# A change to a kernel

A Trainium2 kernel in raw Bass. Each change is traced through the code before it is run; then its result is given, and at the end why.

## The inputs

From the reference program:

~~~python
D_MODEL = 1024
BATCH = 1
SEQ = 512
DEPTH = 2
MLA_HEADS = 8
MLA_NOPE_DIM = 128
MLA_ROPE_DIM = 64
MLA_V_DIM = 128
MLA_Q_RANK = 384
MLA_KV_RANK = 256
ROPE_THETA = 10000.0
SWA_Q_HEADS = 16
SWA_KV_HEADS = 4
SWA_HEAD_DIM = 64
WINDOW = 128
REL_BUCKETS = 32
REL_MAX_DIST = 128
D_FF = 4 * D_MODEL
BLOCK = 128
LN_EPS = 1e-5
RMS_EPS = 1e-6
DEPTH_2 = 1
CHUNK = 64
Q_BLOCK = 128
EPS = 1e-6
MLSTM_HEADS = 4
MLSTM_HD = D_MODEL // MLSTM_HEADS
MLSTM_W = MLSTM_HEADS * MLSTM_HD
CONV_K = 4
DIFF_HEADS = 8
DIFF_HD = D_MODEL // (2 * DIFF_HEADS)
DIFF_W = DIFF_HEADS * 2 * DIFF_HD
RET_HEADS = 4
RET_HD = D_MODEL // RET_HEADS
RET_W = RET_HEADS * RET_HD
FFN_HIDDEN = -(-8 * D_MODEL // (3 * 256)) * 256
IN_SIZES = (MLSTM_W, MLSTM_W, MLSTM_W, MLSTM_W, MLSTM_HEADS, MLSTM_HEADS,
            DIFF_W, DIFF_W, DIFF_W,
            RET_W, RET_W, RET_W, RET_W,
            3 * D_MODEL)
N_IN = sum(IN_SIZES)
_drawn_inputs = setup_inputs
def setup_inputs(seed=0):
    out = dict(first_inputs(seed))
    for name, value in second_inputs(seed + 1).items():
        if name != "x":
            out[name + "_2"] = value
    return out
def setup_inputs(seed=0):
    import zlib
    import numpy as np
    out = dict(_drawn_inputs(seed))
    spreads = {}
    factors = {'mla_g_q': 8.0,
     'mla_g_kv': 8.0,
     'swa_sinks': 8.0,
     'rel_bias': 2.801,
     'diff_lambda_2': 4.661}
    for name, (base, spread) in spreads.items():
        noise = np.random.default_rng([zlib.crc32(name.encode()), seed]).standard_normal(out[name].shape)
        drawn = base * np.exp(spread * noise) if base else spread * noise
        out[name] = __import__('jax').numpy.asarray(drawn.astype(out[name].dtype))
    for name, factor in factors.items():
        out[name] = (out[name] * factor).astype(out[name].dtype)
    return out
~~~

## The kernel

This version passes the check below. Parts that the changes do not touch are left out, as marked.

~~~python
import numpy as np
from contextlib import ExitStack
P = 128
S = 512
T = S // P
D = 1024
KD = D // P
CH = 2048
MLA_HEADS, NOPE, ROPE, VDIM, QR, KVR = 8, 128, 64, 128, 384, 256
SWA_KV, SWA_DH, WINDOW, BUCKETS = 4, 64, 128, 32
SWA_G = 4
D_FF = 4 * D
FFN = 2816
FT = FFN // P
ALPHA = 4 ** 0.25
LN_EPS, RMS_EPS = 1e-5, 1e-6
MLA_SCALE = (NOPE + ROPE) ** -0.5
BIG = float(2.0 ** 100)
DIFF_SCALE = 64 ** -0.5
# ... lines 20 to 26 stand in the diff
    ("swa", 6, 9, 4, 32, 1, 5),
    ("ot", 0, 1, 2, 2, 0, 0),
# ... lines 29 to 43 left out
BASE, _at = {}, [0] * 6
for _name, *_n in PLAN:
    BASE[_name] = tuple(_at)
    _at = [a + b for a, b in zip(_at, _n)]
CHUNKS = _at[0]
def constants():
    f = np.float32
    i, j = np.arange(P)[:, None], np.arange(P)[None, :]
    half = ROPE // 2
# ... lines 53 to 92 left out
    def then(self, engine, instruction):
        self.k += 1
        instruction.then_inc(self.sem, 1)
        engine.wait_ge(self.sem, self.value())
def build(nc, a, out):
# ... lines 98 to 101 left out
    ds = bass.ds
    ctx = ExitStack()
    def sb(name, shape, dt=F32):
        return ctx.enter_context(nc.sbuf_tensor(name, shape, dt))
    def sem(name):
        return ctx.enter_context(nc.semaphore(name))
    X = sb("X", [P, T, D])
    Y = sb("Y", [P, T, D])
    XH, XL = sb("XH", [P, KD, S], F32R), sb("XL", [P, KD, S], F32R)
    YH, YL = sb("YH", [P, KD, S], F32R), sb("YL", [P, KD, S], F32R)
    RAW = [sb(f"RAW{s}", [P, CH]) for s in range(2)]
    WH = [sb(f"WH{s}", [P, CH], F32R) for s in range(2)]
    WL = [sb(f"WL{s}", [P, CH], F32R) for s in range(2)]
    GB = sb("GB", [P, 2, D])
    ident, identR = sb("ident", [P, P]), sb("identR", [P, P], F32R)
# ... lines 117 to 119 left out
    vec = sb("vec", [P, 112])
# ... lines 121 to 124 left out
    A = [ctx.enter_context(nc.psum_tensor(f"A{t}", [P, S], F32)) for t in range(4)]
    B = [ctx.enter_context(nc.psum_tensor(f"B{m}", [P, S], F32)) for m in range(2)]
    C = [ctx.enter_context(nc.psum_tensor(f"C{m}", [P, S], F32)) for m in range(2)]
    def cut(at, *shape):
        n = int(np.prod(shape))
        assert at + n <= 10240
        v = ar[:, at:at + n]
        if len(shape) == 2:
            v = v.rearrange("p (a b) -> p a b", a=shape[0])
        if len(shape) == 3:
            v = v.rearrange("p (a b c) -> p a b c", a=shape[0], b=shape[1])
        return v
    def grid(t, k, n, at=0):
        return t[:, at:at + k * n].rearrange("p (k n) -> p k n", k=k)
    def f32(ap):
        return ap.bitcast(F32)
    def tok(t):
        return slice(t * P, (t + 1) * P)
    def ln_b(n):
        return 8 * n
    NG0, NG2, GQ, GKV, SUBLN, CONV = 24, 32, 40, 43, 45, 48
# ... lines 146 to 148 left out
    hi_ready, lo_ready = sem("hi_ready"), sem("lo_ready")
    chunk_done = sem("chunk_done")
    tok_done = sem("tok_done")
    feat_done = sem("feat_done")
    a_free = [sem(f"a_free{t}") for t in range(4)]
    b_free = [sem(f"b_free{m}") for m in range(2)]
    c_free = [sem(f"c_free{m}") for m in range(2)]
# ... lines 156 to 162 left out
    def s_(name):
        if name not in stage_sems:
            stage_sems[name] = sem(name)
        return stage_sems[name]
# ... lines 167 to 175 left out
    def mlp_tile(name, n):
        return (0 if name == "mlp0" else 32) + n
# ... lines 178 to 187 stand in the diff
            return B[t], b_free[t], rb // 2 + 2, 3
        u = n0 + t - 2
        return C[u % 2], c_free[u % 2], u // 2, 2
    def head_out(name, m):
        u = BASE[name][3] + 2 + m
# ... lines 193 to 199 stand in the diff
    def eight_banks(a, b, c):
        four = [(A[t], a_free[t], a) for t in range(4)]
        rest = [(B[m], b_free[m], b // 2) for m in range(2)] + [(C[m], c_free[m], (c + 1 - m) // 2) for m in range(2)]
        return four + rest
    def banks_of(name):
        _, ra, rb, n0, _, _ = BASE[name]
# ... lines 206 to 208 left out
        _, ra, _, n0, _, _ = BASE[phase]
# ... lines 210 to 218 left out
    def wait_tok(e, t, g, c):
        if t < 3:
            e.wait_ge(tok_done, 3 * g + t + 1)
        else:
            e.wait_ge(chunk_done, c + 1)
    def wait_feat(e, m, f, c):
        if m == 0:
            e.wait_ge(feat_done, f + 1)
        else:
            e.wait_ge(chunk_done, c + 1)
# ... lines 229 to 242 stand in the diff
    G_I, G_F, G_T, G_L = cut(0, S), cut(512, S), cut(1024, S), cut(1536, S)
    G_B, G_U, G_EM, G_0, G_M = cut(2048, S), cut(2560, S), cut(3072, S), cut(3584, S), cut(9232, S)
    L_Q, L_K, L_V, L_A = cut(0, 2, S), cut(1024, 2, S), cut(2048, T, 258), cut(3080, T, S)
# ... lines 246 to 251 left out
    DIFF_STEPS, HEADS = 32, 8
# ... lines 253 to 257 left out
    W_MAX, W_NEG, W_SUM, W_ES, W_DEN, W_INV, NEGSINK, LAM = 100, 108, 116, 124, 132, 140, 148, 164
    NEGHALF, EPSILON, LN_EPSILON = 168, 172, 248
    U_COL, EM_COL, H_DEN, H_INV, H_SS, H_R, SLOPE = 192, 208, 224, 228, 232, 236, 240
    def stat(at, n=1):
        return st[:, at:at + n]
# ... lines 263 to 265 left out
    def _(sp):
# ... lines 267 to 278 left out
        def load_tokens(c0, w, halves=2):
# ... lines 280 to 291 left out
        w_in = rows(a["mla_w_in"][0])
        for kh in range(2):
            load_x(2 * kh)
# ... lines 295 to 306 stand in the diff
        w_uk = a["mla_w_uk"][0].rearrange("(k p) h v -> p k (h v)", p=P)
# ... lines 308 to 320 stand in the diff
        load_mlp(BASE["mlp0"][0], a["mlp_w_up"][0], a["mlp_w_down"][0])
        c0, w_kv, w_q = BASE["swa"][0], rows(a["kv_w_shared"]), rows(a["swa_w_q"][0])
        for j, src in enumerate((w_kv[:, :, 0:256], w_q[:, :, 0:256], w_kv[:, :, 256:512],
# ... lines 324 to 328 left out
        OFF = dict(mq=0, mk=D, mv=2 * D, mo=3 * D, gate_if=4 * D, dq=4 * D + 8, dk=5 * D + 8, dv=6 * D + 8,
                   rq=7 * D + 8, rk=8 * D + 8, rv=9 * D + 8, rg=10 * D + 8, gates=11 * D + 8)
        c0 = BASE["if"][0]
# ... lines 332 to 343 left out
        def load_mix(c0, n, w_o):
            for h in range(2):
                for kh in range(2):
                    c = c0 + 4 * h + kh
                    at = OFF["gates"] + n * D + 512 * h
# ... lines 349 to 357 left out
        c0 = BASE["diff"][0]
# ... lines 359 to 363 left out
        for n in range(2):
            c, at = c0 + HEADS + n, OFF["gates"] + D + 256 * n
            load(c, slot(c), (grid(RAW[slot(c)], 8, 256), w[:, :, at:at + 256]))
        c0, w_o = BASE["mix2"][0], rows(a["w_diff_out_2"][0])
        for n, (src, at) in enumerate(((w_o, 0), (w, OFF["gates"] + D + 512), (w_o, 512))):
# ... lines 369 to 372 left out
        c0, w_up, w_down = BASE["ffn"][0], rows(a["w_ffn_in_2"][0]), rows(a["w_ffn_out_2"][0])
# ... lines 374 to 392 left out
    def _(pe):
        def mm(dst, l, r, first, last):
            return nc.tensor.matmul(dst, l, r, start=first, stop=last)
        def mm3(dst, lh, ll, rh, rl, first, last):
            mm(dst, lh, rh, first, False)
            mm(dst, lh, rl, False, False)
            return mm(dst, ll, rh, False, last)
        def tokens(c, s, xh, xl, k0, nk, n, rnd, first=True, last=True, ready=None):
            pe.wait_ge(lo_ready, c + 1)
            wh, wl = grid(WH[s], nk, n), grid(WL[s], nk, n)
            for t in range(T):
                if first:
                    pe.wait_ge(a_free[t], rnd)
                for j in range(nk):
                    k = k0 + j
                    if ready and t == 0:
                        ready(k)
                    m = mm3(A[t][:, 0:n], xh[:, k, tok(t)], xl[:, k, tok(t)], wh[:, j, :], wl[:, j, :],
                            first and j == 0, last and j == nk - 1)
                if t == T - 1:
                    m.then_inc(chunk_done, 1)
                elif last:
                    m.then_inc(tok_done, 1)
        def tokens_half(c0, h, r0, xh, xl, ready=None):
            for kh in range(2):
                c = c0 + 2 * h + kh
                tokens(c, slot(c), xh, xl, 4 * kh, 4, 512, r0 + h, kh == 0, kh == 1, ready)
        def tokens_full(c0, r0, xh, xl, ready=None):
# ... lines 421 to 450 left out
        def features_edge(c, use, name, done, apart=P):
# ... lines 452 to 485 left out
        def features(c, s, xh, xl, use):
            pe.wait_ge(lo_ready, c + 1)
            wh, wl = grid(WH[s], KD, 256), grid(WL[s], KD, 256)
# ... lines 489 to 499 left out
        def transposed_tiles(name, src, done):
# ... lines 501 to 503 left out
            for t, k in order:
                bank, free, n = banks[k]
# ... lines 506 to 519 left out
        transposed_tiles("xt", X, lambda t: (x_in[t], 16))
# ... lines 521 to 530 stand in the diff
                for j in range(4):
# ... lines 532 to 594 stand in the diff
                mm(A[banks[h]][:, 0:n], M_QN[z][:, h, tok(q)], M_KN[z][:, h, 0:n], True, False)
                mm(A[banks[h]][:, n - P:n], identR[:], causalR[:], False, False)
            for h in range(2):
                rows = slice(64 * h, 64 * h + 64)
                mm(A[banks[h]][:, 0:n], M_QR[z][rows, tok(q)], M_KR[rows, 0:n], False, True).then_inc(s_("pair_s"), 1)
        def pair_weights(j):
            q = j % T
            for h in range(2):
                u = n0 + 2 * j + h
                pe.wait_ge(c_free[u % 2], u // 2)
                pe.wait_ge(s_("pair_p"), 2 * j + h + 1)
                for k in range(q + 1):
                    r = nc.tensor.transpose(C[u % 2][:, tok(k)], M_P[j % 2][:, h, tok(k)], ident[:])
                r.then_inc(s_("pair_t"), 1)
# ... lines 609 to 615 stand in the diff
                pe.wait_ge(c_free[u % 2], u // 2 + 1)
# ... lines 617 to 623 stand in the diff
            for u in (2 * x, 2 * x + 1):
                pair_unit(1, u)
        for j in range(PAIR_STEPS):
# ... lines 627 to 645 stand in the diff
            def down(i, h):
# ... lines 647 to 665 left out
        c0, ra, rb, n0, _, _ = BASE["swa"]
# ... lines 667 to 670 left out
        def query_part(p):
            g, m, half = 1 + p // 4, p // 2 % 2, p % 2
            c = c0 + 2 + g
            wh, wl = grid(WH[slot(c)], KD, 256), grid(WL[slot(c)], KD, 256)
# ... lines 675 to 684 left out
        def block_scores(j):
            g, n, bank = j // T, j % T, 2 * (j % 2)
# ... lines 687 to 741 left out
        c0, _, rb, n0, _, _ = BASE["if"]
# ... lines 743 to 778 left out
        c0, ra, rb, n0, _, _ = BASE["ml"]
# ... lines 780 to 818 left out
        c0, ra, rb, n0, _, _ = BASE["ret"]
# ... lines 820 to 835 left out
        c0, ra, rb, n0, _, _ = BASE["diff"]
# ... lines 837 to 928 left out
        c0, ra, _, n0, _, _ = BASE["mix2"]
# ... lines 930 to 935 left out
        for kh in range(2):
            tokens(c0 + 2 + kh, slot(c0 + 2 + kh), XH, XL, 4 * kh, 4, 512, ra + 1, kh == 0, kh == 1)
        for kh in range(2):
# ... lines 939 to 944 left out
        c, ra, rb, _, _, _ = BASE["ffn"]
        use, done = rb // 2, 0
        for n, tiles in enumerate((8, 8, 6)):
# ... lines 948 to 954 left out
            for h in range(2 if n < 2 else 1):
                for kh in range(2):
                    nk = min(4, tiles - 4 * kh)
# ... lines 958 to 961 left out
        for t, kh in ((0, 0), (1, 0), (0, 1), (1, 1), (2, 0), (2, 1), (3, 0), (3, 1)):
            nk = (4, 2)[kh]
            wh, wl = grid(WH[slot(c + kh)], nk, 512), grid(WL[slot(c + kh)], nk, 512)
# ... lines 965 to 976 left out
    def _(act):
        def split(c, per=0, i=0, more=None):
            if c >= CHUNKS:
                return
            s = slot(c)
            act.wait_ge(raw_in[s], 16 * (c // 2 + 1) + i * (16 * (per // 2)))
            if more is not None:
                act.wait_ge(raw_more[s], more)
            if c >= 2:
                act.wait_ge(chunk_done, c - 1 + i * per)
            n = columns(c)
            nc.scalar.activation(WH[s][:, 0:n], RAW[s][:, 0:n], ACT.Copy).then_inc(hi_ready, 1)
        def copy(dst, src, scale=1.0):
            return nc.scalar.activation(dst, src, ACT.Copy, scale=scale)
        def hi_transposed(name, dst):
            for k, (bank, _, _) in enumerate(banks_of(name)):
                act.wait_ge(turned, turn(name, k + 1))
                copy(dst[:, k, :], bank[:]).then_inc(turned_hi, 1)
        def hi_half(name, half, pairs, g=None, b=None):
            for p in pairs:
                act.wait_ge(turned, turn(name, 4 * half + p + 1))
                bank = edge_bank(name, half, p)[0]
# ... lines 999 to 1006 left out
        copy(identR[:], ident[:]).then_inc(masks_done, 1)
# ... lines 1008 to 1014 stand in the diff
                wait(t)
                nc.scalar.activation(C_N[:, t, at:at + width], A[t][:, 0:width], ACT.Square, scale=width ** -0.5,
                                     accum_out=stat(SS + 4 * n + t)).then_inc(s_("in_ss"), 1)
            for t in range(T):
                act.wait_ge(s_("in_r"), 4 * n + t + 1)
# ... lines 1020 to 1044 stand in the diff
            for h in range(2):
                if j >= 2:
# ... lines 1047 to 1050 left out
        def pair_weights(j):
            u, n = n0 + 2 * j, (j % T + 1) * P
            act.wait_ge(s_("pair_t"), 2 * j + 1)
            copy(M_PT[:, 0, 0:n], C[u % 2][:, 0:n]).then_inc(c_free[u % 2], 1)
        def pair_hi(j):
            i, q = j // T, j % T
            act.wait_ge(s_("pair_o"), j + 1)
# ... lines 1058 to 1082 stand in the diff
                split(c + 1)
        def deviation(name, t):
            act.wait_ge(norm_stats, norm(name, t + 1))
            nc.scalar.activation(stat(RS + t), stat(MV + 2 * t + 1), ACT.Sqrt, bias=stat(LN_EPSILON)).then_inc(norm_root, 1)
        def scaled(name, t):
            act.wait_ge(norm_inverse, norm(name, t + 1))
            copy(Y[:, t, :], Y[:, t, :], stat(RS + t)).then_inc(norm_scaled, 1)
# ... lines 1090 to 1125 left out
        c0, _, _, _, g0, f0 = BASE["swa"]
# ... lines 1127 to 1194 left out
        nc.scalar.activation(G_L, G_T, ACT.Exp, scale=-1.0).then_inc(s_("if_e"), 1)
# ... lines 1196 to 1198 left out
        c0, ra, rb, n0, g0, f0 = BASE["ml"]
        def head_rms(name, i, inv):
            for t in range(T):
                bank, free, n, per = head_bank(name, t)
# ... lines 1203 to 1205 left out
                else:
                    act.wait_ge(s_(name + "_o"), T * i + t + 1)
                    copy(L_H[:, t, :], bank[:, 0:256]).then_inc(free, 1)
# ... lines 1209 to 1211 left out
        def head_hi(name, i):
            for m in range(2):
                act.wait_ge(s_(name + "_t"), 2 * i + m + 1)
                copy(YH[:, ds(i * 2 + m, 1), :].rearrange("p a n -> p (a n)"), head_out(name, m)[0][:]).then_inc(s_(name + "_hi"), 1)
        def head_tokens(i, func):
            for t in range(T):
                if t < 3:
                    act.wait_ge(tok_done, 3 * g0 + t + 1 + i * 3)
                else:
                    act.wait_ge(chunk_done, c0 + 4 + i * 4)
                copy(L_V[:, t, 0:256], A[t][:, 0:256])
# ... lines 1223 to 1229 stand in the diff
        def before_conv(i, j):
            for m in range(2):
                if m == 0:
                    act.wait_ge(feat_done, f0 + j + 1 + i * 2)
                else:
                    act.wait_ge(chunk_done, c0 + j + 1 + i * 4)
                copy(L_PRE[:, m, 3:3 + S], B[m][:]).then_inc(b_free[m], 1)
# ... lines 1237 to 1262 left out
        nc.scalar.activation(G_EM, G_EM, ACT.Exp, scale=-1.0).then_inc(s_("if_g"), 1)
# ... lines 1264 to 1281 left out
        c0, ra, rb, n0, g0, f0 = BASE["ret"]
# ... lines 1283 to 1310 left out
        c0, _, _, _, g0, _ = BASE["dv"]
# ... lines 1312 to 1320 left out
        c0, ra, rb, n0, _, f0 = BASE["diff"]
# ... lines 1322 to 1381 left out
        c0, ra, _, _, g0, _ = BASE["mix2"]
# ... lines 1383 to 1395 left out
        c0, ra, _, _, g0, _ = BASE["wout"]
# ... lines 1397 to 1424 left out
        c, ra, rb, _, _, f0 = BASE["ffn"]
        use = rb // 2
# ... lines 1427 to 1443 left out
        for h in range(2):
            for t in range(T):
                act.wait_ge(a_free[t], ra + 5 + h)
                nc.scalar.activation(SQUARES[:, t, 512 * h:512 * h + 512], Y[:, t, 512 * h:512 * h + 512], ACT.Square,
                                     scale=D ** -0.5, accum_out=stat(SS + 4 * h + t)).then_inc(s_("fin_ss"), 1)
# ... lines 1449 to 1453 left out
    def _(dve):
        step = Tally(dve_step)
        tt, stt, ts = nc.vector.tensor_tensor, nc.vector.scalar_tensor_tensor, nc.vector.tensor_scalar
        def then(x):
            step.then(dve, x)
        def split(c, per=0, i=0):
            if c >= CHUNKS:
                return
            s = slot(c)
            dve.wait_ge(hi_ready, c + 1 + i * per)
            n = columns(c)
            tt(WL[s][:, 0:n], RAW[s][:, 0:n], f32(WH[s][:, 0:n]), ALU.subtract).then_inc(lo_ready, 1)
        def lo_transposed(name, hi, lo):
            for k, (bank, free, _) in enumerate(banks_of(name)):
                dve.wait_ge(turned_hi, turn(name, k + 1))
                tt(lo[:, k, :], bank[:], f32(hi[:, k, :]), ALU.subtract).then_inc(free, 1)
        def lo_half(name, half, pairs, at, op):
            for p in pairs:
                dve.wait_ge(turned_hi, turn(name, 4 * half + p + 1))
                bank, free, _ = edge_bank(name, half, p)
                for e in range(2):
                    k, cols = 2 * p + e, slice(256 * half, 256 * half + 256)
# ... lines 1476 to 1478 left out
        nc.vector.memset(ROWS_T, 0.0).then_inc(rows_zero, 1)
        nc.vector.memset(ones[:], 1.0)
        split(0)
# ... lines 1482 to 1489 stand in the diff
        for g in range(SWA_KV):
            ts(stat(NEGSINK + 4 * g, 4).rearrange("p (e q) -> p e q", e=2),
               SINK_T[:, 4 * g:4 * g + 4].rearrange("p (q e) -> p e q", e=2), -1.0, None, ALU.mult)
        then(tt(LAMP_T, LAMB_T.rearrange("p (a b) n -> p a b n", b=2)[:, :, 0, :],
                LAMB_T.rearrange("p (a b) n -> p a b n", b=2)[:, :, 1, :], ALU.mult))
        nc.vector.tensor_reduce(stat(LAM, 2), LAMP_T, AX.X, ALU.add).then_inc(s_("lam_dot"), 1)
# ... lines 1496 to 1536 stand in the diff
            for h in range(2):
                dve.wait_ge(s_("pair_s"), 2 * j + h + 1)
                nc.vector.tensor_reduce(stat(NM + 4 * h + q), A[2 * (j % 2) + h][:, 0:(q + 1) * P], AX.X, ALU.max,
                                        negate=True).then_inc(s_("pair_m"), 1)
        def pair_normal(j):
            q = j % T
            n = (q + 1) * P
            for h in range(2):
                dve.wait_ge(a_free[2 * (j % 2) + h], ra + j // 2 + 1)
                then(nc.vector.reciprocal(stat(RINV + 4 * h + q), stat(SUM + 4 * h + q)))
                ts(M_P[j % 2][:, h, 0:n], M_P[j % 2][:, h, 0:n], stat(RINV + 4 * h + q), None, ALU.mult).then_inc(s_("pair_p"), 1)
        def pair_weights(j):
            u, n = n0 + 2 * j + 1, (j % T + 1) * P
            dve.wait_ge(s_("pair_t"), 2 * j + 2)
            nc.vector.tensor_copy(M_PT[:, 1, 0:n], C[u % 2][:, 0:n]).then_inc(c_free[u % 2], 1)
        def pair_lo(j):
            i, q = j // T, j % T
# ... lines 1554 to 1584 stand in the diff
        def moments(ln, t):
            then(half_moments(t, 1))
# ... lines 1587 to 1620 left out
        def residual(name, ln, n):
            c0, ra, _, _, g0, _ = BASE[name]
            for h in range(2):
                if h or n % 2:
                    split(c0 + 2 * h + 1)
                if h == 0:
# ... lines 1627 to 1633 stand in the diff
                    else:
# ... lines 1635 to 1637 left out
        def mlp(name, before, ln, n):
            c0, ra, rb, _, g0, f0 = BASE[name]
            def group(i, first, last):
                for j in range(4):
                    split(c0 + j + 1, 8, i)
                    for m in range(2):
                        n8 = 8 * i + 2 * j + m
                        dve.wait_ge(b_free[m], rb // 2 + j + 1 + i * 4)
                        tt(SQ_T[:, m, :], R_T[:, m, :], R_T[:, m, :], ALU.mult).then_inc(mlp_squared, 1)
                        dve.wait_ge(mlp_hi, mlp_tile(name, 0) + n8 + 1)
                        tt(YL[:, 2 * j + m, :], SQ_T[:, m, :], f32(YH[:, 2 * j + m, :]), ALU.subtract).then_inc(mlp_lo, 1)
# ... lines 1649 to 1675 left out
        c0, ra, rb, n0, _, f0 = BASE["swa"]
# ... lines 1677 to 1730 left out
        c0, _, _, _, _, f0 = BASE["if"]
# ... lines 1732 to 1757 left out
        c0, ra, rb, n0, _, f0 = BASE["ml"]
# ... lines 1759 to 1794 left out
        for m, at in enumerate((U_COL, EM_COL)):
# ... lines 1796 to 1823 left out
        c0, ra, rb, n0, _, f0 = BASE["ret"]
# ... lines 1825 to 1850 left out
        c0 = BASE["dv"][0]
        for c in range(c0, c0 + 4):
            split(c + 1)
        c0, ra, rb, n0, _, f0 = BASE["diff"]
# ... lines 1855 to 1908 left out
        c0, ra, _, _, g0, _ = BASE["mix2"]
# ... lines 1910 to 1926 left out
        c0, ra, _, _, g0, _ = BASE["wout"]
# ... lines 1928 to 1966 left out
        c, ra, rb, _, g0, f0 = BASE["ffn"]
        use, done, silus = rb // 2, 0, 0
# ... lines 1969 to 2010 left out
        tt, ts = nc.gpsimd.tensor_tensor, nc.gpsimd.tensor_scalar
        def then(x):
            step.then(pool, x)
        nc.gpsimd.memset(st[:], 0.0).then_inc(s_("st_zero"), 1)
        pool.wait_ge(s_("st_zero"), 1)
        for at, value in ((NEGHALF, -0.5), (EPSILON, RMS_EPS), (LN_EPSILON, LN_EPS)):
# ... lines 2017 to 2034 left out
        for at, n in ((NG0, 0), (NG2, 2)):
# ... lines 2036 to 2041 left out
        for at, n, m, src in vectors:
# ... lines 2043 to 2120 left out
~~~

## The check

Each version is built for the chip and then run in the instruction-level simulator with its race detector on. The run must end, and the outputs must be finite and agree with the reference within bounds. A version can fail by a data race, a semaphore race, a deadlock, NaN or inf, wrong values, a read of memory that it has not written, or a refusal by the build. The simulator fills memory that was never written with NaN and refuses most reads of bytes that still belong to an earlier tile.

## Change 1, to the kernel above

~~~diff
--- before.py
+++ after.py
@@ -20,7 +20,7 @@
 LAM_INIT = 0.2
 PLAN = [
     ("xt", 0, 1, 2, 2, 0, 0),
-    ("in", 4, 2, 2, 7, 1, 0),
+    ("in", 4, 2, 0, 7, 1, 0),
     ("pair", 8, 8, 0, 32, 0, 0),
     ("wo0", 4, 3, 0, 4, 2, 0),
     ("mlp0", 32, 9, 32, 4, 8, 16),
@@ -178,10 +178,19 @@
     def slot(c):
         return c % 2
     def wait_unit(e, i, u):
-        if u in (5, 7):
-            e.wait_ge(chunk_done, BASE["pair"][0] + 2 * i + (1 if u == 5 else 2))
+        if u in (4, 6):
+            e.wait_ge(chunk_done, BASE["pair"][0] + 2 * i + (1 if u == 4 else 2))
         else:
-            e.wait_ge(s_("pair_f"), 6 * i + min(u, 5) + 1)
+            e.wait_ge(s_("pair_f"), 5 * i + min(u, 4) + 1)
+    def unit_bank(n):
+        return n % 2 if n < PAIR_AHEAD else 0
+    def unit_taken(n):
+        if n < PAIR_AHEAD:
+            return s_("pair_u%d" % (n % 2)), n // 2 + 1
+        return s_("pair_u0"), (PAIR_AHEAD + 1) // 2 + n - PAIR_AHEAD + 1
+    def units_of(j):
+        i = (j + 6) // T
+        return i, () if i >= PAIRS else ((4,), (5, 6), (0, 1), (2, 3))[j % T]
     def head_bank(name, t):
         _, _, rb, n0, _, _ = BASE[name]
         if t < 2:
@@ -193,7 +202,9 @@
         return C[u % 2], c_free[u % 2], u // 2, 2
     def columns(c):
         p = c - BASE["pair"][0] if isinstance(c, int) else -1
-        return 4 * QR if isinstance(c, int) and c < 2 else 512 if 0 <= p < 8 and p % 2 else CH
+        if isinstance(c, int) and c < 4:
+            return 4 * QR
+        return (1664, 512)[p % 2] if 0 <= p < 8 else CH
     def c_all_free(pe, n):
         pe.wait_ge(c_free[0], (n + 1) // 2)
         pe.wait_ge(c_free[1], n // 2)
@@ -229,14 +240,14 @@
     cosT, sinT = xtmp[:, 0, :], xtmp[:, 1, :]
     RELB, ONEHOT, WINDOW_T, HEADS_T = (ar[0:32, 4300:4316], ar[0:32, 4320:4704], ar[0:16, 4704:5088], Y[0:16, T - 1, 0:3 * P])
     CAUSAL_T, FUTURE_T, SINK_T, LAMB_T = cut(5500, P), cut(5628, P), cut(5760, 16), cut(5780, 4, 64)
-    ROWS_T, LAMP_T = cut(4000, 2, P), cut(6040, 2, 64)
+    ROWS_T, LAMP_T = cut(4000, 2, P), cut(3800, 2, 64)
     M_QN, M_KN = [cut(1024 * z, 2, S) for z in range(2)], [cut(2048 + 1024 * z, 2, S) for z in range(2)]
     M_QR, M_P = [cut(4096 + 512 * z, S) for z in range(2)], [cut(5120 + 1024 * z, 2, S) for z in range(2)]
     M_V = [Y[:, z, :].rearrange("p (t n) -> p t n", t=T) for z in range(2)]
     M_PT = Y[:, 2, :].rearrange("p (h n) -> p h n", h=2)
-    M_T, M_KR = cut(8192, 2, S), cut(9216, S)
-    PAIRS, PAIR_STEPS, PAIR_UNITS = 4, 16, 8
-    C_N = cut(0, T, QR + KVR)
+    M_T, M_KR = cut(9112, 2, S), cut(8600, S)
+    PAIRS, PAIR_STEPS, PAIR_UNITS, PAIR_AHEAD = 4, 16, 7, 11
+    C_N = cut(6040, T, QR + KVR)
     R_T, SQ_T = cut(0, 2, S), cut(1024, 2, S)
     W_V, W_Q, W_KG = cut(0, T, 256), cut(1024, 2, 2, S), cut(3072, SWA_KV, S)
     W_B, W_S, W_PT = cut(5120, 2, 4, 256), cut(7168, 2, 4, 256), cut(9216, 2, S)
@@ -295,12 +306,9 @@
             load_x(2 * kh + 1)
             load(kh, slot(kh), (grid(RAW[kh], 4, QR), w_in[:, 4 * kh:4 * kh + 4, 0:QR]))
         for kh in range(2):
-            g, w, r0 = grid(RAW[kh], 4, 512), w_in[:, 4 * kh:4 * kh + 4, :], QR + KVR
-            half = ROPE // 2
+            g, w, r0 = grid(RAW[kh], 4, 384), w_in[:, 4 * kh:4 * kh + 4, :], QR + KVR
             load(2 + kh, slot(2 + kh),
                  (g[:, :, 256:320], w[:, :, r0:r0 + ROPE]), (g[:, :, 320:384], w[:, :, r0:r0 + ROPE]),
-                 *[(g[:, :, 384 + half * q:384 + half * q + half],
-                    w[:, :, r0 + half * (1 - q % 2):r0 + half * (1 - q % 2) + half]) for q in range(4)],
                  (g[:, :, 0:KVR], w[:, :, QR:QR + KVR]))
         c0 = BASE["pair"][0]
         w_uv = a["mla_w_uv"][0].rearrange("(k p) h v -> p k (h v)", p=P)
@@ -308,13 +316,11 @@
         w_uq = a["mla_w_uq"][0].rearrange("(k p) h v -> p k (h v)", p=P)
         with sp.Fori(0, PAIRS) as i:
             s = slot(c0)
-            g, hw, half = grid(RAW[s], 3, 512), NOPE + ROPE, ROPE // 2
+            g, hw = grid(RAW[s], 3, 384), NOPE + ROPE
             load(c0 + 2 * i, s,
                  *[(g[:, :, 128 * h:128 * h + 128], w_uq[:, :, ds(i * (2 * hw) + hw * h, NOPE)]) for h in range(2)],
                  *[(g[:, :, 256 + 64 * h:256 + 64 * h + 64], w_uq[:, :, ds(i * (2 * hw) + hw * h + NOPE, ROPE)]) for h in range(2)],
-                 *[(g[:, :, 384 + 64 * h + half * q:384 + 64 * h + half * q + half],
-                    w_uq[:, :, ds(i * (2 * hw) + hw * h + NOPE + half * (1 - q), half)]) for h in range(2) for q in range(2)],
-                 (grid(RAW[s], 2, 256, 1536), w_uk[:, :, ds(i * 256, 256)]))
+                 (grid(RAW[s], 2, 256, 1152), w_uk[:, :, ds(i * 256, 256)]))
             s = slot(c0 + 1)
             load(c0 + 1 + 2 * i, s, (grid(RAW[s], 2, 256), w_uv[:, :, ds(i * 256, 256)]))
         load_tokens(BASE["wo0"][0], a["mla_w_o"][0])
@@ -521,10 +527,15 @@
         _, ra, rb, n0, _, _ = BASE["in"]
         for kh in range(2):
             tokens(kh, slot(kh), XH, XL, 4 * kh, 4, QR, ra, kh == 0, kh == 1, ready_of("xt"))
-        for kh in range(2):
-            c, s = 2 + kh, slot(2 + kh)
-            pe.wait_ge(lo_ready, c + 1)
-            wh, wl = grid(WH[s], 4, 512), grid(WL[s], 4, 512)
+        def in_rope(kh):
+            wh, wl = grid(WH[slot(2 + kh)], 4, 384), grid(WL[slot(2 + kh)], 4, 384)
+            pe.wait_ge(lo_ready, 3 + kh)
+            for j in range(4):
+                k = 4 * kh + j
+                r = mm3(B[1][:], wh[:, j, KVR:384], wl[:, j, KVR:384], XH[:, k, :], XL[:, k, :], k == 0, k == 7)
+            return r
+        def in_keys(kh):
+            wh, wl = grid(WH[slot(2 + kh)], 4, 384), grid(WL[slot(2 + kh)], 4, 384)
             for t in range(T):
                 if kh == 0:
                     pe.wait_ge(a_free[t], ra + 1)
@@ -532,63 +543,82 @@
                     k = 4 * kh + j
                     r = mm3(A[t][:, 0:KVR], XH[:, k, tok(t)], XL[:, k, tok(t)], wh[:, j, 0:KVR], wl[:, j, 0:KVR],
                             k == 0, k == 7)
-                if kh == 1:
-                    r.then_inc(s_("in_kv"), 1)
-            for m in range(2):
-                for j in range(4):
-                    k, cols = 4 * kh + j, slice(256 + P * m, 384 + P * m)
-                    r = mm3(B[m][:], wh[:, j, cols], wl[:, j, cols], XH[:, k, :], XL[:, k, :], k == 0, k == 7)
-                if m == 1:
+                if t == T - 1:
                     r.then_inc(chunk_done, 1)
                 elif kh == 1:
                     r.then_inc(s_("in_kv"), 1)
+        def queries_by_feature():
+            for k in range(3):
+                u = n0 + 2 + k
+                pe.wait_ge(c_free[u % 2], u // 2)
+                for t in range(T):
+                    pe.wait_ge(a_free[t], ra + 1)
+                    r = nc.tensor.transpose(C[u % 2][:, tok(t)], C_N[:, t, tok(k)], ident[:])
+                r.then_inc(s_("in_t"), 1)
+        in_rope(0)
         pe.wait_ge(rows_in, ROWS_N * 16)
         pe.wait_ge(consts_in, CONSTS_N * 16)
         for m in range(2):
             r = nc.tensor.transpose(C[n0 % 2][:, tok(m)], ROWS_T[:, m, :], ident[:])
         r.then_inc(s_("vec_t"), 1)
         mm(C[(n0 + 1) % 2][0:16, 0:3 * P], RELB, ONEHOT, True, True).then_inc(s_("vec_t"), 1)
-        for k in range(5):
-            u = n0 + 2 + k
-            pe.wait_ge(c_free[u % 2], u // 2)
-            for t in range(T):
-                pe.wait_ge(a_free[t], ra + (1 if k < 3 else 2))
-                r = nc.tensor.transpose(C[u % 2][:, tok(t)], C_N[:, t, tok(k)], ident[:])
-            r.then_inc(s_("in_t"), 1)
-        c_all_free(pe, n0 + 7)
+        in_keys(0)
+        in_rope(1).then_inc(s_("in_rope"), 1)
+        queries_by_feature()
+        in_keys(1)
         pe.wait_ge(masks_done, 1)
         pe.wait_ge(consts_done, 1)
+        in_c = n0
+        def keys_by_feature():
+            for k in (3, 4):
+                u = in_c + 2 + k
+                pe.wait_ge(c_free[u % 2], u // 2)
+                for t in range(T):
+                    pe.wait_ge(a_free[t], BASE["in"][1] + 2)
+                    r = nc.tensor.transpose(C[u % 2][:, tok(t)], C_N[:, t, tok(k)], ident[:])
+                r.then_inc(s_("in_t"), 1)
         c0, ra, rb, n0, _, _ = BASE["pair"]
-        pe.wait_ge(s_("kr_ready"), 1)
-        for m in range(2):
-            pe.wait_ge(b_free[m], rb // 2)
         def pair_unit(i, u):
-            c = c0 + 2 * i + (1 if u >= 6 else 0)
-            sl = slot(c)
-            if u in (0, 6):
+            c = c0 + 2 * i + (1 if u >= 5 else 0)
+            sl, n = slot(c), PAIR_UNITS * i + u
+            bank = B[unit_bank(n)]
+            if u in (0, 5):
                 pe.wait_ge(lo_ready, c + 1)
-            pe.wait_ge(s_("pair_u"), PAIR_UNITS * i + u)
-            if u >= 6:
+            if n >= PAIR_AHEAD:
+                pe.wait_ge(*unit_taken(n - 1))
+            elif n >= 2:
+                pe.wait_ge(*unit_taken(n - 2))
+            elif n == 1:
+                pe.wait_ge(s_("rope_taken"), 1)
+            if u >= 5:
                 wh, wl = grid(WH[sl], 2, 256), grid(WL[sl], 2, 256)
                 for x in range(2):
-                    t = 2 * (u - 6) + x
+                    t = 2 * (u - 5) + x
                     for k in range(2):
-                        r = mm3(B[0][:, 256 * x:256 * x + 256], YH[:, 3 + k, tok(t)], YL[:, 3 + k, tok(t)],
+                        if n == 5 and x == 0:
+                            pe.wait_ge(c_free[(in_c + 5 + k) % 2], (in_c + 5 + k) // 2 + 1)
+                        r = mm3(bank[:, 256 * x:256 * x + 256], YH[:, 3 + k, tok(t)], YL[:, 3 + k, tok(t)],
                                 wh[:, k, :], wl[:, k, :], k == 0, k == 1)
             else:
-                keys = u in (2, 3)
+                keys = u in (3, 4)
                 nk, x0 = (2, 3) if keys else (3, 0)
-                at = P * (u - 2) if keys else P * (u if u < 2 else u - 2)
-                wh, wl = (grid(w[sl], 2, 256, 1536) if keys else grid(w[sl], 3, 512) for w in (WH, WL))
+                at = P * (u - 3) if keys else P * u
+                wh, wl = (grid(w[sl], 2, 256, 1152) if keys else grid(w[sl], 3, 384) for w in (WH, WL))
                 for k in range(nk):
-                    r = mm3(B[0][:], wh[:, k, at:at + P], wl[:, k, at:at + P], YH[:, x0 + k, :], YL[:, x0 + k, :], k == 0, k == nk - 1)
-            r.then_inc(chunk_done if u in (5, 7) else s_("pair_f"), 1)
+                    if n < 5:
+                        cu = in_c + 2 + x0 + k
+                        pe.wait_ge(c_free[cu % 2], cu // 2 + 1)
+                    r = mm3(bank[:], wh[:, k, at:at + P], wl[:, k, at:at + P], YH[:, x0 + k, :], YL[:, x0 + k, :], k == 0, k == nk - 1)
+            r.then_inc(chunk_done if u in (4, 6) else s_("pair_f"), 1)
         def pair_scores(j):
             i, q, z = j // T, j % T, (j // T) % 2
             n = (q + 1) * P
             if q == 0:
-                pe.wait_ge(s_("pair_u"), PAIR_UNITS * i + 6)
+                for u in (3, 4):
+                    pe.wait_ge(*unit_taken(PAIR_UNITS * i + u))
                 pe.wait_ge(s_("qr_ready"), i + 1)
+            if j == 0:
+                pe.wait_ge(s_("kr_ready"), 1)
             banks = [2 * (j % 2) + h for h in range(2)]
             for h in range(2):
                 pe.wait_ge(a_free[banks[h]], ra + j // 2)
@@ -609,7 +639,10 @@
         def pair_values(j):
             i, q = j // T, j % T
             if q == 0:
-                pe.wait_ge(s_("pair_u"), PAIR_UNITS * (i + 1))
+                for u in (5, 6):
+                    pe.wait_ge(*unit_taken(PAIR_UNITS * i + u))
+            if j == 0:
+                pe.wait_ge(*unit_taken(PAIR_AHEAD - 2))
             pe.wait_ge(s_("pair_lo"), j)
             for h in range(2):
                 u = n0 + 2 * j + h
@@ -617,7 +650,22 @@
                 for k in range(q + 1):
                     r = mm(B[1][:, tok(h)], M_V[i % 2][:, k, tok(h)], M_PT[:, h, tok(k)], k == 0, k == q)
             r.then_inc(s_("pair_o"), 1)
-        for u in range(PAIR_UNITS):
+        def output_part(t):
+            c = BASE["wo0"][0]
+            wh, wl = grid(WH[slot(c)], 4, 512), grid(WL[slot(c)], 4, 512)
+            if t == 0:
+                pe.wait_ge(lo_ready, c + 1)
+                pe.wait_ge(*unit_taken(PAIRS * PAIR_UNITS - 1))
+                pe.wait_ge(s_("pair_lo"), 8)
+            else:
+                pe.wait_ge(s_("wo_x"), t)
+            for k in range(4):
+                r = mm3(B[0][:], XH[:, k, tok(t)], XL[:, k, tok(t)], wh[:, k, :], wl[:, k, :], k == 0, k == 3)
+            r.then_inc(chunk_done if t == T - 1 else s_("wo_f"), 1)
+        pair_unit(0, 0)
+        pair_unit(0, 1)
+        keys_by_feature()
+        for u in range(2, PAIR_UNITS):
             pair_unit(0, u)
         for x in range(2):
             pair_scores(x)
@@ -627,19 +675,22 @@
             pair_weights(j)
             if j + 2 < PAIR_STEPS:
                 pair_scores(j + 2)
-            i, u = (j + 6) // T, 2 * ((j + 2) % T)
-            if i < PAIRS:
+            i, us = units_of(j)
+            for u in us[:1]:
                 pair_unit(i, u)
+            if 10 < j < 15:
+                output_part(j - 11)
             pair_values(j)
-            if i < PAIRS:
-                pair_unit(i, u + 1)
+            for u in us[1:]:
+                pair_unit(i, u)
+        pe.wait_ge(s_("wo_x"), T)
         pe.wait_ge(s_("pair_lo"), PAIR_STEPS)
         def b_all_free(n):
             pe.wait_ge(b_free[0], (n + 1) // 2)
             pe.wait_ge(b_free[1], n // 2)
         def normed(ln):
             return lambda t: (norm_scaled, norm(ln, t + 1))
-        tokens_half(BASE["wo0"][0], 0, BASE["wo0"][1], XH, XL)
+        tokens(BASE["wo0"][0] + 1, slot(BASE["wo0"][0] + 1), XH, XL, 4, 4, 512, BASE["wo0"][1])
         tokens_edge(BASE["wo0"][0] + 2, BASE["wo0"][1] + 1, XH, XL, "ln0", normed("ln0"))
         def mlp(name, first, first_done, last, last_done):
             c0, ra, rb, _, _, _ = BASE[name]
@@ -1008,7 +1059,7 @@
         split(0)
         hi_transposed("xt", XH)
         split(1)
-        split(2, more=16 * 6)
+        split(2, more=16 * 2)
         act.wait_ge(s_("st_zero"), 1)
         def latents(n, wait, at, width):
             for t in range(T):
@@ -1020,25 +1071,31 @@
                 nc.scalar.activation(C_N[:, t, at:at + width], A[t][:, 0:width], ACT.Copy,
                                      scale=stat(RS + 4 * n + t)).then_inc(a_free[t], 1)
         latents(0, lambda t: wait_tok(act, t, 0, 1), 0, QR)
-        split(3, more=16 * 6)
-        split(4, more=16 * 6 + 128)
+        split(3, more=16 * 2)
         act.wait_ge(s_("lam_dot"), 1)
         nc.scalar.activation(stat(LAM, 2), stat(LAM, 2), ACT.Exp).then_inc(s_("lam_exp"), 1)
-        latents(1, lambda t: act.wait_ge(s_("in_kv"), t + 1), QR, KVR)
+        def latents_hi(ks):
+            for k in ks:
+                act.wait_ge(s_("in_t"), k + 1)
+                g = (GQ + k) if k < 3 else (GKV + k - 3)
+                nc.scalar.activation(YH[:, k, :], C[(BASE["in"][3] + 2 + k) % 2][:], ACT.Copy,
+                                     scale=vec[:, g:g + 1]).then_inc(s_("in_hi"), 1)
         act.wait_ge(consts_done, 1)
-        for k in range(5):
-            act.wait_ge(s_("in_t"), k + 1)
-            g = (GQ + k) if k < 3 else (GKV + k - 3)
-            nc.scalar.activation(YH[:, k, :], C[(BASE["in"][3] + 2 + k) % 2][:], ACT.Copy,
-                                 scale=vec[:, g:g + 1]).then_inc(s_("in_hi"), 1)
+        split(4, more=16 * 2 + 64)
+        latents_hi(range(3))
+        latents(1, lambda t: act.wait_ge(s_("in_kv"), t + 1) if t < T - 1 else act.wait_ge(chunk_done, 4), QR, KVR)
         c0, ra, rb, n0, g0, _ = BASE["pair"]
         def pair_unit(i, u):
             wait_unit(act, i, u)
-            if u == 6:
-                x = copy(M_V[i % 2][:, 0:2, :], B[0][:].rearrange("p (t n) -> p t n", t=2))
+            n = PAIR_UNITS * i + u
+            bank = B[unit_bank(n)]
+            if u == 5:
+                x = copy(M_V[i % 2][:, 0:2, :], bank[:].rearrange("p (t n) -> p t n", t=2))
+            elif u == 0:
+                x = copy(M_QN[i % 2][:, 0, :], bank[:])
             else:
-                x = copy((M_QN, M_KN)[u // 2][i % 2][:, 0, :], B[0][:], 1.0 if u == 0 else MLA_SCALE)
-            x.then_inc(s_("pair_u"), 1)
+                x = copy(M_KN[i % 2][:, 0, :], bank[:], MLA_SCALE)
+            x.then_inc(unit_taken(n)[0], 1)
         def pair_exp(j):
             q = j % T
             n = (q + 1) * P
@@ -1058,25 +1115,30 @@
             copy(XH[:, 2 * i:2 * i + 2, tok(q)], B[1][:, 0:256].rearrange("p (h n) -> p h n", h=2)).then_inc(s_("pair_hi"), 1)
         pair_unit(0, 0)
         split(c0 + 1)
-        pair_unit(0, 2)
-        pair_unit(0, 6)
-        split(c0 + 2, more=16 * 6 + 256)
+        latents_hi((3, 4))
+        pair_unit(0, 3)
+        pair_unit(0, 5)
+        split(c0 + 2, more=16 * 2 + 128)
         pair_exp(0)
         pair_unit(1, 0)
         split(c0 + 3)
         pair_exp(1)
-        pair_unit(1, 2)
+        pair_unit(1, 3)
         for j in range(PAIR_STEPS):
-            i, u = (j + 6) // T, 2 * ((j + 2) % T)
+            i, us = units_of(j)
             pair_weights(j)
+            if j in (1, 5):
+                split(c0 + 4 + j // 2, more=16 * 2 + 192 + 64 * (j // T))
             if j + 2 < PAIR_STEPS:
                 pair_exp(j + 2)
-            if i < PAIRS and u != 4:
-                pair_unit(i, u)
+            for u in us:
+                if u in (0, 5) and us[0] == u:
+                    pair_unit(i, u)
             pair_hi(j)
-            if j in (1, 5):
-                split(c0 + 4 + j // 2, more=16 * 6 + 384 + 128 * (j // T))
-            elif j in (2, 6, 9, 10):
+            for u in us[1:]:
+                if u in (0, 3, 5):
+                    pair_unit(i, u)
+            if j in (2, 6, 9, 10):
                 split(c0 + (5 + (j // T) * 2 if j < 9 else j - 1))
         def splits(c0, n):
             for c in range(c0, c0 + n):
@@ -1223,7 +1285,7 @@
                 nc.scalar.activation(L_O[:, t, :], A[t][:, 256:512], func).then_inc(a_free[t], 1)
         def pairs_in(name, kh):
             s = slot(BASE[name][0] + 2 + kh)
-            return 16 * (6 + (32 if s == slot(BASE["pair"][0]) else 0) + (4 if name == "ret" else 0))
+            return 16 * (2 + (16 if s == slot(BASE["pair"][0]) else 0) + (4 if name == "ret" else 0))
         def split_pair(name, kh, i, ahead):
             split(c0 + 2 + kh + (4 if ahead else 0), 4, i, more=pairs_in(name, kh) + 16 + (16 if ahead else 0) + i * 16)
         act.wait_ge(s_("ml_zero"), 1)
@@ -1482,8 +1544,6 @@
         lo_transposed("xt", XH, XL)
         split(1)
         split(2)
-        split(3)
-        split(4)
         dve.wait_ge(consts_in, CONSTS_N * 16)
         nc.vector.tensor_copy(causalR[:], CAUSAL_T)
         nc.vector.tensor_copy(futureR[:], FUTURE_T)
@@ -1496,41 +1556,56 @@
         dve.wait_ge(s_("lam_exp"), 1)
         then(tt(stat(LAM + 2), stat(LAM + 1), stat(LAM), ALU.subtract))
         then(ts(stat(LAM + 2), stat(LAM + 2), -LAM_INIT, None, ALU.add))
-        _, _, rb, n0, _, _ = BASE["in"]
-        for m, table in enumerate((cosT, sinT)):
-            if m == 0:
-                dve.wait_ge(s_("in_kv"), 5)
-            else:
-                dve.wait_ge(chunk_done, 4)
-            x = stt(M_T[:, m, :], B[m][:], MLA_SCALE, table, ALU.mult, ALU.mult)
-            x.then_inc(b_free[m], 1)
-        for m in range(2):
-            dve.wait_ge(b_free[m], rb // 2 + 1)
-        tt(M_KR, M_T[:, 0, :], M_T[:, 1, :], ALU.add).then_inc(s_("kr_ready"), 1)
+        n0 = BASE["in"][3]
         dve.wait_ge(s_("vec_t"), 2)
         then(nc.vector.tensor_copy(vec[:, 0:CONV], C[n0 % 2][:, 0:CONV]))
         nc.vector.tensor_copy(vec[:, CONV:CONV + 64], C[n0 % 2][:, P:P + 64]).then_inc(c_free[n0 % 2], 1)
         tt(HEADS_T, C[(n0 + 1) % 2][0:16, 0:3 * P], WINDOW_T, ALU.add).then_inc(c_free[(n0 + 1) % 2], 1)
         ts(vec[:, SUBLN:SUBLN + 1], vec[:, SUBLN:SUBLN + 1], 1.0 - LAM_INIT, None, ALU.mult).then_inc(consts_done, 1)
-        for k in range(5):
-            u = (n0 + 2 + k) % 2
-            g = (GQ + k) if k < 3 else (GKV + k - 3)
-            dve.wait_ge(s_("in_hi"), k + 1)
-            stt(YL[:, k, :], C[u][:], vec[:, g:g + 1], f32(YH[:, k, :]), ALU.mult, ALU.subtract).then_inc(c_free[u], 1)
+        split(3)
+        dve.wait_ge(s_("lam_exp"), 1)
+        then(tt(stat(LAM + 2), stat(LAM + 1), stat(LAM), ALU.subtract))
+        then(ts(stat(LAM + 2), stat(LAM + 2), -LAM_INIT, None, ALU.add))
+        def latents_lo(ks):
+            for k in ks:
+                u = (BASE["in"][3] + 2 + k) % 2
+                g = (GQ + k) if k < 3 else (GKV + k - 3)
+                dve.wait_ge(s_("in_hi"), k + 1)
+                stt(YL[:, k, :], C[u][:], vec[:, g:g + 1], f32(YH[:, k, :]), ALU.mult, ALU.subtract).then_inc(c_free[u], 1)
+        def rotated(bank, scale=None):
+            half = ROPE // 2
+            for q in range(4):
+                to, of = slice(half * q, half * q + half), slice(half * (q ^ 1), half * (q ^ 1) + half)
+                if scale:
+                    x = stt(M_T[to, 1, :], bank[of, :], scale, sinT[to, :], ALU.mult, ALU.mult)
+                else:
+                    x = tt(M_T[to, 1, :], bank[of, :], sinT[to, :], ALU.mult)
+            return x
+        split(4)
+        latents_lo(range(3))
+        dve.wait_ge(s_("in_rope"), 1)
+        then(rotated(B[1], MLA_SCALE))
+        stt(M_T[:, 0, :], B[1][:], MLA_SCALE, cosT, ALU.mult, ALU.mult).then_inc(s_("rope_taken"), 1)
+        dve.wait_ge(s_("rope_taken"), 1)
+        tt(M_KR, M_T[:, 0, :], M_T[:, 1, :], ALU.add).then_inc(s_("kr_ready"), 1)
         c0, ra, rb, n0, _, _ = BASE["pair"]
         def pair_unit(i, u):
             wait_unit(dve, i, u)
-            if u == 7:
-                x = nc.vector.tensor_copy(M_V[i % 2][:, 2:4, :], B[0][:].rearrange("p (t n) -> p t n", t=2))
+            n = PAIR_UNITS * i + u
+            bank = B[unit_bank(n)]
+            if u == 6:
+                x = nc.vector.tensor_copy(M_V[i % 2][:, 2:4, :], bank[:].rearrange("p (t n) -> p t n", t=2))
             elif u == 1:
-                x = nc.vector.tensor_copy(M_QN[i % 2][:, 1, :], B[0][:])
-            elif u == 3:
-                x = ts(M_KN[i % 2][:, 1, :], B[0][:], MLA_SCALE, None, ALU.mult)
+                x = nc.vector.tensor_copy(M_QN[i % 2][:, 1, :], bank[:])
+            elif u == 4:
+                x = ts(M_KN[i % 2][:, 1, :], bank[:], MLA_SCALE, None, ALU.mult)
             else:
-                x = tt(M_T[:, u - 4, :], B[0][:], (cosT, sinT)[u - 4], ALU.mult)
-            x.then_inc(s_("pair_u"), 1)
-            if u == 5:
-                dve.wait_ge(s_("pair_u"), PAIR_UNITS * i + 6)
+                dve.wait_ge(*((s_("qr_ready"), i) if i else (s_("kr_ready"), 1)))
+                then(rotated(bank))
+                x = tt(M_T[:, 0, :], bank[:], cosT, ALU.mult)
+            x.then_inc(unit_taken(n)[0], 1)
+            if u == 2:
+                dve.wait_ge(*unit_taken(n))
                 tt(M_QR[i % 2], M_T[:, 0, :], M_T[:, 1, :], ALU.add).then_inc(s_("qr_ready"), 1)
         def pair_max(j):
             q = j % T
@@ -1554,31 +1629,45 @@
             dve.wait_ge(s_("pair_hi"), j + 1)
             tt(XL[:, 2 * i:2 * i + 2, tok(q)], B[1][:, 0:256].rearrange("p (h n) -> p h n", h=2),
                f32(XH[:, 2 * i:2 * i + 2, tok(q)]), ALU.subtract).then_inc(s_("pair_lo"), 1)
+        def output_part(t):
+            c = BASE["wo0"][0]
+            if t < T - 1:
+                dve.wait_ge(s_("wo_f"), t + 1)
+            else:
+                dve.wait_ge(chunk_done, c + 1)
+            x = X[:, t, 0:512]
+            stt(x, x, ALPHA, B[0][:], ALU.mult, ALU.add).then_inc(s_("wo_x"), 1)
+        pair_unit(0, 1)
         split(c0 + 1)
-        for u in (1, 3, 4, 5, 7):
+        latents_lo((3, 4))
+        for u in (2, 4, 6):
             pair_unit(0, u)
         split(c0 + 2)
         pair_max(0)
         pair_unit(1, 1)
         split(c0 + 3)
         pair_max(1)
-        pair_unit(1, 3)
+        pair_unit(1, 2)
         pair_normal(0)
         for j in range(PAIR_STEPS):
-            i, u = (j + 6) // T, 2 * ((j + 2) % T)
+            i, us = units_of(j)
             if j + 1 < PAIR_STEPS:
                 pair_normal(j + 1)
             pair_weights(j)
+            if j in (1, 5):
+                split(c0 + 4 + j // 2)
             if j + 2 < PAIR_STEPS:
                 pair_max(j + 2)
-            if i < PAIRS and u == 4:
-                pair_unit(i, u)
+            for u in us[:1]:
+                if u in (2, 4):
+                    pair_unit(i, u)
+            if 10 < j < 15:
+                output_part(j - 11)
             pair_lo(j)
-            if i < PAIRS:
-                pair_unit(i, u + 1)
-            if j in (1, 5):
-                split(c0 + 4 + j // 2)
-            elif j in (2, 6, 9, 10):
+            for u in us[1:]:
+                if u in (1, 6):
+                    pair_unit(i, u)
+            if j in (2, 6, 9, 10):
                 split(c0 + (5 + (j // T) * 2 if j < 9 else j - 1))
         def half_moments(t, h):
             return nc.vector.bn_stats(stat(ST6 + 12 * t + 6 * h, 6), Y[:, t, 512 * h:512 * h + 512])
@@ -1627,7 +1716,11 @@
                     split(c0 + 2)
                 for t in range(T):
                     wait_tok(dve, t, g0 + h, c0 + 2 * h + 1)
-                    stt(Y[:, t, 512 * h:512 * h + 512], X[:, t, 512 * h:512 * h + 512], ALPHA, A[t][:], ALU.mult, ALU.add).then_inc(a_free[t], 1)
+                    y, x = (v[:, t, 512 * h:512 * h + 512] for v in (Y, X))
+                    if name == "wo0" and h == 0:
+                        tt(y, x, A[t][:], ALU.add).then_inc(a_free[t], 1)
+                    else:
+                        stt(y, x, ALPHA, A[t][:], ALU.mult, ALU.add).then_inc(a_free[t], 1)
                     dve.wait_ge(a_free[t], ra + h + 1)
                     if h == 0:
                         half_moments(t, 0)
~~~

### Trace

1. Hunks in order.
- PLAN "in": B count 2 to 0, so every later `rb` drops by 2.
- `wait_unit`, `unit_bank`, `unit_taken`, `units_of`: seven units per pair; semaphores `pair_f`, `pair_u0`, `pair_u1`; banks B[0], B[1].
- `columns`: chunks 0..3 have 1536 columns, pair chunks 1664/512.
- Layout: LAMP_T, M_T, M_KR and C_N move.
- SP: swapped rope columns are no longer loaded.
- PE: `in_rope`, `in_keys`, `queries_by_feature`, `keys_by_feature`, new unit waits, `output_part`, wo0 half 0 reduced to one chunk.
- ACT: `more` counts, `latents_hi`, units, moved splits, `pairs_in`.
- DVE: splits 3 and 4 moved, LAM lines repeated, `rotated`, `latents_lo`, units, `output_part`, `residual`.

2. DMA counts. Chunks 2 and 3 each now make 3 transfers instead of 7, and `more` goes from 96 to 32, so the extras count 2. A w_uq chunk goes from 9 transfers to 5, extras 4, +64. Slot 0: chunk 4 waits 32+64; c0+2 waits 32+128; j=1 gives c0+4 with 32+192; j=5 gives c0+6 with 32+192+64=288=32+4·64. `pairs_in` uses 2+16 for slot 0 and 2 for slot 1. All agree. Columns: 3·384=1152, plus 2·256 at 1152, ends at 1664.

3. Layout. C_N is 6040..8600 (4·640), M_KR 8600..9112, M_T 9112..10136, below 10240. LAMB_T ends at 6036. LAMP_T 3800..3928 stays below ROWS_T at 4000. M_P[0] is 5120..6144 and nominally overlaps C_N from 6040. Even j has at most n=384, so h=1 reaches 5632+384=6016. M_P[1] (6144..7168) does overlap C_N: ACT writes it in `pair_exp(1)`, after `pair_s`, which PE raises after `keys_by_feature`; the Trainium skill's TensorE page says matmuls complete in program order. M_KN[1] over LAMP_T comes far later, past `lam_dot`.

4. C units. "in" has n0=2. Queries use u=4,5,6: c_free[0]>=2, c_free[1]>=2, c_free[0]>=3. The xt phase gives one each, the vec and HEADS_T reads a second each, and k=0 the third of bank 0. Keys u=7,8 need c_free[1]>=3 and c_free[0]>=4, given by k=1 and k=2. Pair n0=9 needs c_free[1]>=4, given by k=3. The total is still 7.

5. The "in" sequence on PE. Does `in_rope(0)` overwrite B[1] still being read from xt? It waits `lo_ready` 3, raised by DVE's `split(2)`, issued after `lo_transposed("xt")` on a strict-FIFO queue; ACT's bank read precedes that DVE read through `turned_hi`. chunk_done: `in_keys(0)` gives 3, `in_keys(1)` gives 4; `in_kv` gets 3, matching `latents(1)`. A[t] is rewritten behind `a_free[t], ra + 1`.

6. Could the start deadlock? DVE waits `lam_exp` before `split(3)`. ACT reaches that Exp after `latents(0)` and its `split(3)`, which needs chunk_done 2, raised with only lo_ready 2. DVE then waits `vec_t` 2, issued before `in_keys(0)`. Then lo_ready 4 frees `in_rope(1)`. ACT's `split(4)` needs chunk_done 3 from `in_keys(0)`, already passed. DVE `split(4)`, `latents_lo(range(3))` and `in_rope` follow in an order PE can serve: `in_rope(1)` precedes queries. The producer of `in_r` is in left-out lines and unchanged.

7. The repeated LAM lines recompute `LAM + 2` from the same two inputs: LAM is exponentiated once by ACT, and `LAM + 2` is not an input of the first subtract. Same value, so the duplicate is waste.

8. `rotated`. Output block q reads block q^1 of the bank and multiplies sinT of block q. The old loads put weight half 1−q%2 in block q, so the product is identical. Are the operands legal? Blocks start at 0, 32, 64, 96; in0 is PSUM, in1 SBUF, so only one tensor input is from PSUM, and the two-SBUF-inputs quadrant hazard of the Trainium skill's VectorE page does not arise. Key path: `then(rotated(...))`, stt, `rope_taken`, then M_KR. Unit 2 waits `kr_ready` or `qr_ready` >= i before M_T is reused.

9. Unit semaphores. n=0..10 alternate banks; even units give pair_u0 1..6, odd give pair_u1 1..5; n=11 expects 6+0+1=7; n=27 expects 23. n=1 waits `rope_taken`, n=2..10 wait n−2, n=11 waits n=10. ACT and DVE both increment pair_u0, but each unit's matmul waits the previous reader of that bank, so increments are serial and no wait is met by a stray one. `pair_f`: units 0,1,2,3,5 give 5i+1..5i+5, and min(u,4)+1 gives 5 for u=5. chunk_done at u=4 and u=6 matches.

10. Consumers. Scores j=0 wait n=3 and n=4, implying n=1, 0, 2 by the chain, plus `qr_ready` and `kr_ready`. Pair 1 waits n=10, 11; head 0 of QN is n=7 on pair_u1, already waited by PE when n=9 was issued. Values at j=0 put results in B[1], behind `unit_taken(9)`, the last odd unit. YH/YL: unit n=0 waits c_free for u=4,5,6; n=3 for u=7,8.

11. Loop order. `units_of`: j=0 gives (1,4); j=1 (1,5),(1,6); j=2 (2,0),(2,1); j=3 (2,2),(2,3); j=9 (3,5),(3,6); j=10 none. At j=1 ACT `split(c0+4)` needs chunk_done 7, raised by (1,4) at j=0. PE's (2,0) needs lo_ready c0+5, given by DVE's split at j=1. At j=2 PE issues (2,0), values, (2,1); ACT takes unit 0 before `pair_hi`, DVE unit 1 after `pair_lo`. At j=3 DVE takes 2 before, ACT 3 after. No cycle. M_QN[0] is overwritten at j=2, after scores(3) was issued at j=1.

12. `output_part`, j=11..14. XH rows k=0..3 are pairs 0 and 1, complete at `pair_lo` 8. B[0] is free at unit 27. lo_ready 13 comes from the split at j=9. chunk_done goes to 13 at t=3, then `tokens(c0+1)` gives 14. DVE waits `wo_f` t+1 (at t=3, chunk_done 13) before `pair_lo`, and PE issues that part before `pair_values`. X becomes ALPHA·X plus the k 0..3 sum; `residual` adds A without ALPHA for h=0 only. DVE's later read of X is ordered: PE waits `wo_x` T before the tokens whose `tok_done` DVE awaits.

13. Later B users. xt leaves b_free 1 each, and rb=2 gives 1; pair reads of B are closed by `pair_lo` 16 and `wo_x` 4 before mlp0.

14. Weighing. No fault was found on the printed lines. The riskiest new accesses are B[1] passing from ahead-units to values, closed by `pe.wait_ge(*unit_taken(PAIR_AHEAD - 2))`, and the cross-quadrant `rotated` reads, which keep one PSUM and one SBUF input. The version is expected to pass.

Verdict before the run: it passes the check (chance of passing: 84 in 100).

### Result

The version passed the check. It also gave the right result on a Trainium2 chip.

## Why change 1 passed

A near version failed with a data race:

~~~text
PsumBankConflict: PSUM bank conflict (core 0): DVE READ(C0) and the earlier PE WRITE(C0) both use PSUM bank 6, partitions 0-31, and nothing orders them: the earlier instruction is PE instruction #289 and engine DVE is only synchronized with PE instructions through #285.
Prior Instruction I-958 :  PE Matmult wait:S[a_free3]>=3 out=[dt.float32@C0_set+384:[[512, 128], [1, 128]]] in=[dt.float32@ident_set:[[128, 128], [1, 128]], dt.float32@ar_set+8472:[[10240, 128], [1, 128]]] start_tensor_calc=True stop_tensor_calc=True is_transpose=True tile_size=(128, 128) tile_position=(0, 0)  update:S[in_t]++1
[cut]
~~~

From that version to this one:

~~~diff
--- before.py
+++ after.py
@@ -1569,5 +1569,5 @@
         def latents_lo(ks):
             for k in ks:
-                u = (n0 + 2 + k) % 2
+                u = (BASE["in"][3] + 2 + k) % 2
                 g = (GQ + k) if k < 3 else (GKV + k - 3)
                 dve.wait_ge(s_("in_hi"), k + 1)
@@ -1601,4 +1601,5 @@
                 x = ts(M_KN[i % 2][:, 1, :], bank[:], MLA_SCALE, None, ALU.mult)
             else:
+                dve.wait_ge(*((s_("qr_ready"), i) if i else (s_("kr_ready"), 1)))
                 then(rotated(bank))
                 x = tt(M_T[:, 0, :], bank[:], cosT, ALU.mult)
~~~

The easiest place to break was `latents_lo`, which is called twice around a rebinding. `latents_lo(range(3))` runs while `n0` is `BASE["in"][3]`, which is 2. Then `c0, ra, rb, n0, _, _ = BASE["pair"]` makes `n0` 9, and `latents_lo((3, 4))` runs after that. The passing version reads `u = (BASE["in"][3] + 2 + k) % 2`: k=3 gives C[1] and k=4 gives C[0], as PE's `in_c` and ACT's `latents_hi` have it.

The near version wrote `(n0 + 2 + k) % 2`. With 9, k=3 picks C[0], where PE was transposing k=4. DVE had waited only for `in_hi` 4, so it was synchronized with PE through #285, the end of k=3's transposes. The message's write is #289, four later. Its source offset 8472 = 6040 + 3·640 + 512 is tile t=3, k=4, and its output is C0+384. The rule, from Python, is that a nested function reads its outer variable when called. The conflict itself is the bank rule of the Trainium skill's PSUM page.

The other differing hunk adds a wait before `rotated(bank)`. The message does not concern it, and what its absence alone would do was not run.

The trace in hindsight. The forecast was right. Step 4 came nearest the deciding place: its "`c_free[1]>=4`, given by k=3" holds only because `latents_lo` uses `BASE["in"][3]`. With `n0` at 9, k=3 would read and free C[0]. The step used the right banks without testing that index after the rebinding, and step 14 named other accesses as the riskiest. Step 8 did close the M_T reuse with the added wait. Recounted and agreeing: extras 288, units 7, 23 for n=27, lo_ready 13 and chunk_done 14. The pass settles the doubts on startup order, the `rotated` operands and B[1]'s handover, in the simulator and in the reported chip run. Step 6 rested partly on left-out lines for `in_r`.

To carry over. When a change moves calls of a nested helper past a line that rebinds a phase variable such as `n0`, recompute each bank index with the value at the call, and compare it with the banks the other engines use for the same tile.
